# A change to a kernel

A Trainium2 kernel in Tile. Each change is traced through the code before it is run; then its result is given, and at the end why.

## The inputs

From the reference program:

~~~python
D_MODEL = 1024
BATCH = 1
SEQ = 1024
DEPTH = 1
DEC_BATCH = 8
DEC_SEQ = 4
PAST_LEN = 2048
PAGE_SIZE = 128
D_MIX = D_MODEL
D_CONV = D_MIX // 4
CONV_WIDTH = 31
H_HGRN = 4
DK_HGRN = 128
D_HGRN = D_MIX // 2
DV_HGRN = D_HGRN // H_HGRN
HGRN_CHUNK = 64
HEAD_DIM = 64
D_ATTN = D_MIX - D_CONV - D_HGRN
H_ATTN = D_ATTN // HEAD_DIM
KV_HEADS = 2
GROUP = H_ATTN // KV_HEADS
WINDOW = 128
ATTN_BLOCK = 128
NUM_BUCKETS = 32
MAX_DISTANCE = 128
D_FF = 4 * D_MODEL
N_MOD = 6
EPS = 1e-6
IN_SIZES = (D_CONV, D_CONV, H_HGRN * DK_HGRN, H_HGRN * DK_HGRN, D_HGRN, D_HGRN,
            D_ATTN, KV_HEADS * HEAD_DIM, KV_HEADS * HEAD_DIM)
IN_WIDTH = sum(IN_SIZES)
kernel_name = "hymba_conv_hgrn2_swa_adaln_step"
_drawn_inputs = setup_inputs
def setup_inputs(seed: int = 0) -> dict:
    key = jax.random.key(seed)
    ks = jax.random.split(key, 26)
    f32 = jnp.float32
    def nrm(k, shape, scale=1.0):
        return scale * jax.random.normal(k, shape, f32)
    w_buf = min(WINDOW, PAST_LEN)
    return {
        "x_prompt": nrm(ks[0], (BATCH, SEQ, D_MODEL)),
        "x_sample": nrm(ks[1], (DEC_BATCH, DEC_SEQ, D_MODEL)),
        "cache_conv": nrm(ks[2], (DEPTH, DEC_BATCH, CONV_WIDTH - 1, D_CONV), 0.5),
        "state_hgrn": nrm(ks[3], (DEPTH, DEC_BATCH, H_HGRN, DK_HGRN, DV_HGRN), 0.5),
        "cache_swa_k": nrm(ks[4], (DEPTH, DEC_BATCH, w_buf, KV_HEADS, HEAD_DIM)),
        "cache_swa_v": nrm(ks[5], (DEPTH, DEC_BATCH, w_buf, KV_HEADS, HEAD_DIM)),
        "c_prompt": nrm(ks[6], (BATCH, D_MODEL)),
        "c_sample": nrm(ks[7], (DEC_BATCH, D_MODEL)),
        "rel_bias": nrm(ks[8], (NUM_BUCKETS, H_ATTN), 0.5),
        "w_ada": nrm(ks[9], (DEPTH, D_MODEL, N_MOD * D_MODEL), 0.5 * D_MODEL ** -0.5),
        "b_ada": nrm(ks[10], (DEPTH, N_MOD * D_MODEL), 0.02),
        "norm_mix_g": 1 + nrm(ks[11], (DEPTH, D_MODEL), 0.05),
        "w_in": nrm(ks[12], (DEPTH, D_MODEL, IN_WIDTH), D_MODEL ** -0.5),
        "conv_w": nrm(ks[13], (DEPTH, CONV_WIDTH, D_CONV), CONV_WIDTH ** -0.5),
        "conv_b": nrm(ks[14], (DEPTH, D_CONV), 0.02),
        "conv_ln_g": 1 + nrm(ks[15], (DEPTH, D_CONV), 0.05),
        "conv_ln_b": nrm(ks[16], (DEPTH, D_CONV), 0.02),
        "hgrn_lb": nrm(ks[17], (DEPTH, H_HGRN * DK_HGRN), 0.5),
        "hgrn_norm_g": 1 + nrm(ks[18], (DEPTH, DV_HGRN), 0.05),
        "attn_sinks": nrm(ks[19], (DEPTH, H_ATTN), 0.5),
        "w_out": nrm(ks[20], (DEPTH, D_MIX, D_MODEL), D_MIX ** -0.5),
        "norm_mlp_g": 1 + nrm(ks[21], (DEPTH, D_MODEL), 0.05),
        "w_up": nrm(ks[22], (DEPTH, D_MODEL, D_FF), D_MODEL ** -0.5),
        "w_down": nrm(ks[23], (DEPTH, D_FF, D_MODEL), D_FF ** -0.5),
        "final_g": 1 + nrm(ks[24], (D_MODEL,), 0.05),
    }
def setup_inputs(seed=0):
    import zlib
    import numpy as np
    out = dict(_drawn_inputs(seed))
    spreads = {}
    factors = {'rel_bias': 16.349,
     'conv_b': 8.0,
     'conv_ln_g': 8.0,
     'conv_ln_b': 44.129,
     'hgrn_norm_g': 8.0,
     'attn_sinks': 64.0,
     'norm_mlp_g': 4.067}
    for name, (base, spread) in spreads.items():
        noise = np.random.default_rng([zlib.crc32(name.encode()), seed]).standard_normal(out[name].shape)
        drawn = base * np.exp(spread * noise) if base else spread * noise
        out[name] = __import__('jax').numpy.asarray(drawn.astype(out[name].dtype))
    for name, factor in factors.items():
        out[name] = (out[name] * factor).astype(out[name].dtype)
    return out
~~~

## The kernel

This version passes the check below. Parts that the changes do not touch are left out, as marked.

~~~python
from contextlib import ExitStack
import numpy as np
import concourse.bass as bass
import concourse.tile as tile
from concourse import mybir
from concourse.masks import make_identity
from concourse._compat import with_exitstack
F32 = mybir.dt.float32
F32R = mybir.dt.float32r
U8 = mybir.dt.uint8
AF = mybir.ActivationFunctionType
ALU = mybir.AluOpType
# ... lines 13 to 15 left out
P = 128
D = 1024
KD = D // P
NP = 1024
NB = 8
NI = 4
NS = NB * NI
T = NP + NS
CW = 352
NCH = T // CW
SP = NP - 2 * CW
FF = 4096
HT = T // 2
HC = HT // 2
SEQ = (2, 1, 6, 7, 4, 5, 3)
CONV = 31
EPS = 1e-6
NEG = -1e30
NC = 9
LW = 383
TZ = 32 * 384
@with_exitstack
def kernel_body(
# ... lines 39 to 45 stand in the diff
    cp = pool(ctx, name="cp", bufs=1)
    big = pool(ctx, name="big", bufs=1)
    rp = pool(ctx, name="rp", bufs=2)
    sm = pool(ctx, name="sm", bufs=2)
    dp = pool(ctx, name="dp", bufs=1, space=DRAM)
    wpool = pool(ctx, name="wpool", bufs=11)
    p1 = ExitStack()
    ps_o = pool(p1, name="ps_o", bufs=5, space=PSUM)
    ps_a = pool(p1, name="ps_a", bufs=1, space=PSUM)
    ps_g = pool(p1, name="ps_g", bufs=2, space=PSUM)
    hx = pool(p1, name="hx", bufs=1)
    hp = pool(p1, name="hp", bufs=7)
    vp = pool(p1, name="vp", bufs=1)
    load = nc.sync.dma_start
    store = nc.sync.dma_start
    mm = nc.tensor.matmul
    tr = nc.tensor.transpose
    stt = nc.vector.scalar_tensor_tensor
    ts = nc.vector.tensor_scalar
    tt = nc.vector.tensor_tensor
    vcopy = nc.vector.tensor_copy
    scopy = nc.scalar.copy
    act = nc.scalar.activation
    def psum(src, tag, shape):
        n = int(np.prod(shape[1:]))
        v = src.tile([P, 512], F32, tag=tag, name="ps" + tag)[: shape[0], :n]
        return v.rearrange("p (a b) -> p a b", b=shape[2]) if len(shape) == 3 else v
    pso = lambda shape: psum(ps_o, "o", shape)
    psg = lambda shape: psum(ps_g, "g", shape)
    pa_bank = ps_a.tile([P, 512], F32, name="pa_bank")
    def bc3(ap, n):
        return ap.unsqueeze(2).to_broadcast([ap.shape[0], ap.shape[1], n])
    def bcm(ap, n):
        return ap.unsqueeze(1).to_broadcast([ap.shape[0], n, ap.shape[1]])
    def v3(ap, b):
        return ap.rearrange("p (a b) -> p a b", b=b)
    def W(n=T, p=P):
        return wpool.tile([P, T], F32, tag="W", name="W")[:p, :n]
    def H(n=516, p=P):
        return hp.tile([P, 516], F32, tag="H", name="H")[:p, :n]
    def HR(n, p=P):
        return hp.tile([P, 516], F32R, tag="H", name="HR")[:p, :n]
    def S(n, p=P, tag=None):
        return sm.tile([P, n], F32, tag=tag or f"s{n}", name="s")[:p]
    cst = W(D, 9)
    load(cst[0:1, :], c_prompt)
    load(cst[1:9, :], c_sample)
    ident = cp.tile([P, P], F32, name="ident")
    make_identity(nc, ident)
    ones = cp.tile([P, P], F32, name="ones")
    nc.vector.memset(ones, 1.0)
    id32 = cp.tile([P, 32], F32, name="id32")
    for j in range(4):
        nc.vector.tensor_copy(id32[j * 32 : j * 32 + 32, :], ident[j * 32 : j * 32 + 32, j * 32 : j * 32 + 32])
    mhalf = cp.tile([P, 16], F32, name="mhalf")
    nc.vector.memset(mhalf, -0.5)
    big_m = big.tile([P, KD, T], F32, name="big_m")
    hh = hx.tile([P, KD, T], F32R, name="hh")
    hl = hx.tile([P, KD, T], F32R, name="hl")
    mod = cp.tile([P, 48, 9], F32, name="mod")
    s1 = cp.tile([P, KD, 9], F32, name="s1")
    s2 = cp.tile([P, KD, 9], F32, name="s2")
    xsp = dp.tile([P, KD, T], F32, name="xsp")
    def keep_clock(n):
        pw = pso([P, P])
        for _ in range(n):
            mm(pw, lhsT=ident, rhs=ident, start=True, stop=True)
    def rms_rstd(rstd, ss, inv):
        nc.gpsimd.tensor_scalar(out=rstd, in0=ss, scalar1=inv, scalar2=EPS, op0=ALU.mult, op1=ALU.add)
        nc.gpsimd.tensor_tensor(out=rstd, in0=rstd, in1=mhalf[: rstd.shape[0], : rstd.shape[1]], op=ALU.pow)
    def ring_load(parts, n):
        raw = rp.tile([P, D], F32, tag="wr", name="wr")
        for lo, hi, src in parts:
            load(v3(raw, n)[:, :, lo:hi], src)
        return raw
    def ring(parts, n, raw=None):
        raw = raw or ring_load(parts, n)
        wh = rp.tile([P, D], F32R, tag="wh", name="wh")
        wl = rp.tile([P, D], F32R, tag="wl", name="wl")
        scopy(wh, raw)
        tt(out=wl, in0=raw, in1=wh.bitcast(F32), op=ALU.subtract)
        return v3(wh, n), v3(wl, n)
    wcol = lambda w, n0, n1: w[0, :, n0:n1].rearrange("(k p) n -> p k n", p=P)
    def gemm(pt, wh, wl, order, rhs, c, first=True, last=True):
        for i, k in enumerate(order):
            a, b = rhs(k, c)
            mm(pt, lhsT=wh[:, k, :], rhs=a, start=(first and i == 0), stop=False)
            mm(pt, lhsT=wh[:, k, :], rhs=b, start=False, stop=False)
            mm(pt, lhsT=wl[:, k, :], rhs=a, start=False, stop=(last and i == len(order) - 1))
# ... lines 135 to 141 stand in the diff
    vec = lambda nm, i=0: vT[:, vo[nm] + i : vo[nm] + i + 1]
    nc.gpsimd.memset(cT, 0.0)
    pc = pso([P, KD, 9])
    for k in range(KD):
        tr(pc[:, k, :], cst[:, k * P : (k + 1) * P], ident[:9, :9])
    cth = v3(H(KD * 9), 9)
    act(cth, pc, AF.Tanh, scale=0.5)
    ts(out=cth, in0=cth, scalar1=0.5, scalar2=0.5, op0=ALU.mult, op1=ALU.add)
# ... lines 150 to 156 stand in the diff
    nc.vector.memset(tabl, 1.0)
    oneh = H(384, 33)
    masks = cp.tile([P, 5, 32], U8, name="masks")
    mraw = H(160)
    vo = {}
    def small_loads():
        load(fold, c_fold)
        load(brow, b_ada[0].rearrange("(a p) -> a p", p=P))
# ... lines 165 to 175 stand in the diff
            r += CONV
            yield
        load(tabl[0:32, :], rel_bias)
        load(oneh, c_onehot)
        yield
        load(snk, sinks[0:1, :].to_broadcast([P, 4]))
        for h in range(4):
            load(snr[h * 32 : h * 32 + 32, :], sinks[0:1, h : h + 1].to_broadcast([32, 1]))
            yield
        load(mraw, c_mask.rearrange("p a b -> p (a b)"))
        yield
    hlg = lambda ct: half[:, ct : ct + 1]
    hlb = lambda ct: half[:, 2 + ct : 3 + ct]
    hhg = half[:, 4:5]
    def ada_early(p):
        st = {}
        def load_raw(q):
            st[q] = W(D).rearrange("p (b k n) -> p b k n", b=2, k=2)
            for i in range(2):
                c0 = i * D + p * 256
                load(st[q][:, i], w_ada[0, q * 256 : (q + 1) * 256, c0 : c0 + 256].rearrange("(k p) n -> p k n", p=P))
        def unit(q):
            pa, pm = pa_bank[:, 0:256], v3(pa_bank[:, 256:292], 18)
            if q < 4:
                if q not in st:
                    load_raw(q)
                for j in range(4):
                    mm(pa[j * 32 : j * 32 + 32, :], lhsT=cT[:, q * 2 + j % 2, :], rhs=st[q][:, j // 2, j % 2, :], start=(q == 0), stop=(q == 3))
                if q == 3:
                    st["m"] = H(256)
                    scopy(st["m"], pa)
            else:
                for i in range(2):
                    mm(pm[:, i, :], lhsT=st["m"][:, i * P : (i + 1) * P], rhs=fold, start=True, stop=True)
                for i in range(2):
                    b = slice(i * 8 + p * 2, i * 8 + p * 2 + 2)
                    tt(out=mod[:, b, :], in0=pm[:, :, i * 9 : i * 9 + 9], in1=bc3(bT[:, b], 9), op=ALU.add)
        return [lambda q=q: unit(q) for q in range(5)], [lambda q=q: load_raw(q) for q in range(4)]
    def ada_block(B):
        pa, pm = pa_bank[:, 0:256], v3(pa_bank[:, 256:512], P)
        st = {}
        def unit(k):
            raw = rp.tile([P, D], F32, tag="ar", name="ar", bufs=1) if k % 2 == 0 else vp.tile([P, D], F32, tag="ar2", name="ar2", bufs=1)
            load(raw, w_ada[0, k * P : (k + 1) * P, B * D : (B + 1) * D])
            for j in range(4):
                mm(pa[j * 32 : j * 32 + 32, :], lhsT=cT[:, k, :], rhs=raw[:, j * 256 : (j + 1) * 256], start=(k == 0), stop=(k == KD - 1))
            if k == KD - 1:
                st["m"] = H(256)
                scopy(st["m"], pa)
        def last():
            for i in range(2):
                tr(pm[:, i, :], st["m"][:, i * P : (i + 1) * P], ident)
            for i in range(2):
                b = slice(B * 8 + i, B * 8 + 8, 2)
                tt(out=mod[:, b, :], in0=v3(pm[:, i, :], 32)[:, :, 0:9], in1=bc3(bT[:, b], 9), op=ALU.add)
        return [lambda k=k: (unit(k), unit(k + 1)) for k in range(0, KD, 2)] + [last]
    xts, dgs = {}, {}
    conv_s = [vp.tile([P, NB, 34], F32, name=f"as{ct}") for ct in range(2)]
    VT = lambda: vp.tile([P, T], F32, tag="V", name="V", bufs=3)
    def x_load(t):
        n = P if t < 8 else NS
        xts[t] = VT()[:n, :D] if t < 3 else W(D, n)
        load(xts[t], x_prompt[0, t * P : (t + 1) * P, :] if t < 8 else x_sample.rearrange("b i d -> (b i) d"))
    def x_tile(t):
        n = P if t < 8 else NS
        xt = xts[t]
        ss, rs = S(1, n, "xss"), S(1, n, "xrs")
        act(hh[:n, t % 2 * 4 : t % 2 * 4 + 4, 2 * CW : 2 * CW + 256], v3(xt, 256), AF.Square, accum_out=ss)
        rms_rstd(rs, ss, 1.0 / D)
        dgs[t] = conv_s[t % 4 // 2].rearrange("p a b -> p (a b)")[:n, t % 2 * P : t % 2 * P + n]
        nc.gpsimd.tensor_scalar(out=dgs[t], in0=ident[:n, :n], scalar1=rs, scalar2=None, op0=ALU.mult)
        for g in range(2):
            px = pso([P, 4, n])
            for k in range(4):
                kk = g * 4 + k
                tr(px[:, k, :], xt[:, kk * P : (kk + 1) * P], ident[:n, :n])
            (scopy if g == 0 and t % 2 else vcopy)(big_m[:, g * 4 : g * 4 + 4, t * P : t * P + n], px)
    def rstd_bc(c):
        pb = pso([P, CW])
        lo, hi = c * CW, (c + 1) * CW
        for t in range(NC):
            a, b = max(lo, t * P), min(hi, t * P + P)
            if a < b:
                dg = dgs[t]
                mm(pb[:, a - lo : b - lo], lhsT=ones[: dg.shape[0], :], rhs=dg[:, a - t * P : b - t * P], start=True, stop=True)
        return pb
    def mod_sample(sv, pb, s, sh, ks, eng=None):
# ... lines 263 to 265 left out
        b4 = lambda v: v[:, ks, 1:9].unsqueeze(3).to_broadcast([P, sv.shape[1], NB, NI])
# ... lines 267 to 272 left out
    def modulate(c, pb, s, sh, tmp, sv, k0=0, k1=KD, xh={}, eng=None):
# ... lines 274 to 278 left out
        for k in range(k0, k1 + 1):
# ... lines 280 to 294 left out
            if k > k0:
                v, hi, lo = v0[k - 1][:, :n], hh[:, k - 1, a].bitcast(F32), hl[:, k - 1, a]
# ... lines 297 to 306 left out
        stt(out=s1[:, a, :], in0=mod[:, 8 + 2 * i : 10 + 2 * i, :], scalar=1.0,
            in1=bc3(vT[:, vo["nmix"] + 2 * i : vo["nmix"] + 2 * i + 2], 9), op0=ALU.add, op1=ALU.mult)
# ... lines 309 to 325 left out
    def proj_units(parts, evac, key=None):
# ... lines 327 to 333 left out
        src = [(lo, hi, wcol(w_in, n0, n0 + hi - lo)) for lo, hi, n0 in parts]
# ... lines 335 to 338 left out
        def quarters(c):
            pt = (psg if c == 0 else pso)([P, CW])
# ... lines 341 to 346 left out
    def lazy(f):
        box = []
        def get():
            if not box:
                box.append(f())
            return box[0]
# ... lines 353 to 434 left out
        while not all(k in done for k in keys):
# ... lines 436 to 454 left out
        for _ in range(30):
# ... lines 456 to 467 left out
        ts(out=pr, in0=ap[:, 0:NP], scalar1=w(0), scalar2=vec("cb", ct), op0=ALU.mult, op1=ALU.add)
        ts(out=sa, in0=asm[:, :, 0:NI], scalar1=w(0), scalar2=vec("cb", ct), op0=ALU.mult, op1=ALU.add)
# ... lines 470 to 487 left out
    def s_conv_ln():
        yield from need("taps0", "taps1")
        for t in range(NC):
# ... lines 491 to 495 left out
            st, ag, rs = S(6, n, "bst"), S(2, n, "bag"), S(1, n, "brs")
# ... lines 497 to 502 left out
            pb = pso([P, 2, n])
# ... lines 504 to 527 left out
    def s_hgrn(h):
# ... lines 529 to 543 left out
        tt(out=Q[:, :NP], in0=Q[:, :NP], in1=f[:, :NP], op=ALU.mult)
# ... lines 545 to 608 left out
        for g in range(2):
            po = pso([P, 4, P])
            ss, rs = S(4, P, "oss"), S(4, P, "ors")
# ... lines 612 to 626 left out
        for g in range(2):
            pt = pso([P, 4 * P])
# ... lines 629 to 637 left out
    def s_hgrn_sample(p):
# ... lines 639 to 651 left out
        tt(out=As, in0=lev(), in1=bcm(ident[:NS, :NS], 2), op=ALU.mult)
        tt(out=q_, in0=q_, in1=f_, op=ALU.mult)
# ... lines 654 to 670 left out
        tt(out=kx[:, :, 1, :], in0=k_, in1=kh.bitcast(F32), op=ALU.subtract)
# ... lines 672 to 713 left out
        pt = pso([NS, 2, P])
        for i in range(2):
            mm(pt[:, i, :], lhsT=id32, rhs=osb[:, i, :], start=True, stop=True)
        ss, rs = S(2, NS, "pss"), S(2, NS, "prs")
# ... lines 718 to 721 left out
        tt(out=ob, in0=pt, in1=bc3(rs, P), op=ALU.mult)
# ... lines 723 to 733 left out
    def s_attn():
# ... lines 735 to 753 left out
        def soft(c, kv, psc):
# ... lines 755 to 760 left out
            nm, den = S(2, P, "nm"), S(2, P, "den")
# ... lines 762 to 807 left out
    def s_attn_sample():
# ... lines 809 to 824 left out
        tt(out=v3(ssc[:, :NP], P), in0=bcm(bs[:, 0:128], NB), in1=bc3(bmk, P), op=ALU.add)
        tt(out=v3(ssc[:, NP:T], NI), in0=bcm(bs[:, 128:132], NB), in1=bc3(bmk, NI), op=ALU.add)
# ... lines 827 to 845 left out
        nm, dn, ex, rc = (S(1, P, t) for t in ("snm", "sdn", "sex", "src"))
        nc.vector.reduce_max(out=nm, in_=ssc, axis=AX.X)
        ts(out=nm, in0=nm, scalar1=snr, scalar2=-1.0, op0=ALU.max, op1=ALU.mult)
        act(ssc, ssc, AF.Exp, bias=nm, accum_out=dn)
        act(ex, snr, AF.Exp, bias=nm)
        tt(out=dn, in0=dn, in1=ex, op=ALU.add)
        nc.vector.reciprocal(rc, dn)
        ts(out=ssc, in0=ssc, scalar1=rc, scalar2=None, op0=ALU.mult)
        yield
        osm = qsm
        for g in range(3):
# ... lines 857 to 866 left out
            scopy(pT[:w], pp[:w])
            yield
            pos = pso([P, 2, NS])
            for h in range(4):
                kv, pr = h // 2, h % 2
                d = slice(kv * 64, kv * 64 + 64)
                for i in range(n):
                    l = vc[:, i, d] if g < 2 else vas[:, d]
                    mm(pos[pr * 64 : pr * 64 + 64, kv, :], lhsT=l, rhs=pT[:w, i, h * 32 : h * 32 + 32],
# ... lines 876 to 882 left out
        scopy(big_m[:, 6:8, NP:T], osm)
# ... lines 884 to 886 left out
    with order:
        smalls = small_loads()
        rb = W()
        ada_e, ada_r = [], []
        for p in range(4):
            a, b = ada_early(p)
            ada_e.append(a)
            ada_r.append(b)
        xh = {}
        parts = [u[NCH + 1](c) for c in range(NCH) for u in u_cg]
        def small_step(n):
            for _ in range(n):
                next(smalls, None)
        def vec_step(dst, src, n):
            pv = pso([P, n])
            tr(pv, src, ident[:n, :n])
            scopy(dst, pv)
        def rb_step(c):
            scopy(rb[:, c * CW : (c + 1) * CW], rstd_bc(c))
        def xh_step(c):
            a = slice(c * CW, (c + 1) * CW)
            for k in range(3):
                if c == 0:
                    xh[k] = VT()
                tt(out=xh[k][:, a], in0=big_m[:, k, a], in1=rb[:, a], op=ALU.mult)
# ... lines 912 to 915 left out
        def mod_step(p, c):
            modulate(c, rb[:, c * CW : (c + 1) * CW], s1, 0, lambda: H(CW),
                     v3(H(2 * NS), NS) if c == NCH - 1 else None, 2 * p, 2 * p + 2, xh, nc.gpsimd)
# ... lines 919 to 935 left out
        vec_step(bT, brow, 48)
        x_load(5)
        small_step(2)
        x_load(6)
        small_step(2)
        u_cg[1][NCH + 2]()
        small_step(4)
        small_step(2)
        x_load(7)
        x_tile(0)
        x_tile(1)
        x_tile(2)
# ... lines 948 to 954 stand in the diff
        ada_step(0, 3)
        ada_step(0, 4)
        keep_clock(2)
        x_tile(3)
        ada_step(1, 0)
        u_cg[1][NCH]()
        mod_step(0, 0)
        next(parts[1], None)
        x_tile(4)
        x_tile(5)
        rb_step(1)
        next(parts[0], None)
# ... lines 967 to 1020 left out
        last_load = store(xsp[:, 4, :], big_m[:, 4, :])
    ctx.enter_context(tc.issue_after(last_load.ins))
    vcopy(masks, v3(mraw, 32))
    for k in (5, 0, 1, 6, 7, 2, 3):
        store(xsp[:, k, :], big_m[:, k, :])
    ts(out=half, in0=vT[:, vo["lg"] : vo["lg"] + 5], scalar1=0.5, scalar2=None, op0=ALU.mult)
    lb6 = cp.tile([P, 6, 4], F32, name="lb6")
    lbt, lbe, lbA, lbB, lbC, lbN = (lb6[:, i, :] for i in range(6))
    raw_lb = vT[:, vo["hlb"] : vo["hlb"] + 4]
    tt(out=lbt, in0=raw_lb, in1=raw_lb, op=ALU.subtract)
    act(lbe, lbt, AF.Exp)
    nc.vector.reciprocal(lbt, lbe)
    tt(out=lbe, in0=lbe, in1=lbt, op=ALU.mult)
    tt(out=lbt, in0=lbe, in1=lbe, op=ALU.subtract)
    ts(out=lbB, in0=lbt, scalar1=-0.5, scalar2=0.5, op0=ALU.mult, op1=ALU.add)
    tt(out=lbA, in0=lbt, in1=lbB, op=ALU.add)
    ts(out=lbC, in0=lbA, scalar1=-1.0, scalar2=1.0, op0=ALU.mult, op1=ALU.add)
    ts(out=lbN, in0=lbB, scalar1=-1.0, scalar2=None, op0=ALU.mult)
# ... lines 1039 to 1046 left out
    for B in range(2, 6):
        u = ada_block(B)
        ada_l.append(u[0] if prev is None else lambda f=prev, g=u[0]: (f(), g()))
        ada_l += u[1:-1]
        prev = u[-1]
    ada_l.append(prev)
    slots = list(range(3, len(dense) - 4))
    at = {}
    for i, u in enumerate(ada_l):
        at.setdefault(slots[int((i + 0.5) * len(slots) / len(ada_l))], []).append(u)
    plan = []
    for i, d in enumerate(dense):
        plan.append(d)
        plan += [(ada_w, u) for u in at.get(i, [])]
# ... lines 1061 to 1064 left out
    streams.append([s_values(), 0.5, 0.0])
# ... lines 1066 to 1077 left out
    env = {}
    ROLE = {2: "B", 1: "A", 6: "A", 7: "E", 4: "D", 5: "C", 3: "B"}
    BLOCK = {"A": (0, 0), "B": (1, 0), "C": (0, 1), "D": (1, 1)}
    UNITS = [(p, j) for p in SEQ for j in range(4)]
    def events(*pairs):
        ev = {}
        for key, us in pairs:
            for i, u in enumerate(us):
                ev.setdefault(u, []).append(key + (i,))
# ... lines 1087 to 1089 left out
    MID = (("S",), (0, 1, 3, 5)), (("L", 6), (1, 2, 4, 6)), (("M",), range(6, 10)), (("L", 7), range(7, 11)), (("X",), range(10, 14))
    EV_DOWN = events(*HEAD, *MID, *LATE, (("L", 3), range(20, 24)))
    EV_LAST = events(*HEAD, *MID, *LATE, (("L", 3), (17, 18, 19, 20)))
    EV_UP = events((("S",), (3, 4, 5, 6)), (("L", 6), (4, 5, 6, 7)), (("M",), (7, 7, 7, 8)), (("L", 7), (8, 8, 8, 9)),
                   (("X",), range(10, 14)), *LATE, (("L", 3), range(20, 24)))
    EV_READ = events(*[(("R", p), range(4 * a - 4, 4 * a)) for a, p in enumerate(SEQ)])
    def hv(buf, n, th):
        return buf[:, n, th * HT : (th + 1) * HT]
    def two(ap):
        return ap.rearrange("p (c w) -> p c w", c=2)
    def tmp():
        return env["nt"].tile([P, HT], F32, tag="t", name="t")
    class Phase:
        def __init__(self, w, row0, col0, ev, src=None, keep=False, a_at=(2, 4)):
# ... lines 1104 to 1109 stand in the diff
            kh, nh = BLOCK[role]
            for ch in range(2):
                t = v3(self.slots[role][ch], 256)
                c0 = self.col0 + nh * 512 + ch * 256
                r0 = self.row0 + kh * 512
                load(t, self.w[0, r0 : r0 + 512, c0 : c0 + 256].rearrange("(k p) n -> p k n", p=P))
                self.raw[role, ch] = t
        def w_sum(self, role, ch):
            if role == "E":
                self.raw["E", ch] = v3(self.slots["E"][ch], 256)
            r = {x: self.raw.get((x, ch)) for x in "ABCDE"}
            if role == "C":
                tt(out=r["C"], in0=r["C"], in1=r["D"], op=ALU.add)
            else:
                x = {"A": "C", "E": "D", "B": "B"}[role]
                tt(out=r[role], in0=r[x], in1=r["A"], op=ALU.subtract)
# ... lines 1126 to 1132 stand in the diff
            t, raw = self.wu[UNITS[u]]
            tt(out=t[:, 1], in0=raw, in1=t[:, 0].bitcast(F32), op=ALU.subtract)
        def rows(self, i):
            return [hv(self.src, kh * 4 + i, th) for kh in range(2) for th in range(2)]
        def sums(self, e):
            if e[0] not in "SM":
                return
            b11, b12, b21, b22 = self.rows(e[-1])
            if e[0] == "S":
                tt(out=b11, in0=b12, in1=b11, op=ALU.subtract)
                s = self.s[e[-1]] = tmp()
                tt(out=s, in0=b22, in1=b11, op=ALU.subtract)
            if e[0] == "M":
                tt(out=b12, in0=b22, in1=b12, op=ALU.subtract)
        def t_cast(self, e):
# ... lines 1148 to 1150 left out
            t = self.tt[p, i] = wpool.tile([P, 2, HT], F32R, tag="W", name="tu")
            if e[0] == "R":
                load(t.bitcast(F32), thd[p][i])
                return
            b11, b12, b21, b22 = self.rows(i)
            s = {2: b21, 1: b11, 6: self.s.get(i), 7: b12, 4: b21, 5: b11, 3: b22}[p]
            scopy(t[:, 0], s)
            self.s[p, i] = s
        def t_lo(self, e):
            if e[0] == "L":
# ... lines 1161 to 1163 left out
                if self.keep:
                    store(thd[p][i], t.bitcast(F32))
# ... lines 1166 to 1168 left out
        def part(self, out, p, j, i, lo, hi, fresh):
            w, t = self.wu[p, j][0], self.tt[p, i][:, :, lo:hi]
            mm(out, lhsT=w[:, 0, i], rhs=t[:, 0], start=fresh and i == 0, stop=False, skip_group_check=not fresh)
            mm(out, lhsT=w[:, 0, i], rhs=t[:, 1], start=False, stop=False, skip_group_check=not fresh)
            mm(out, lhsT=w[:, 1, i], rhs=t[:, 0], start=False, stop=i == 3, skip_group_check=not fresh)
        def product(self, ps, p, j, fresh):
            for c in range(2):
                for i in range(4):
                    self.part(ps[:, c * 512 : c * 512 + HC], p, j, i, c * HC, (c + 1) * HC, fresh)
        def product_rows(self, ps, p):
            for i in range(4):
                for j in range(4):
                    for c in range(2):
                        self.part(ps[j][:, c * 512 : c * 512 + HC], p, j, i, c * HC, (c + 1) * HC, False)
    thd = {p: [dp.tile([P, 2, HT], F32, name=f"th{p}{i}") for i in range(4)] for p in SEQ}
    def bank2():
        n = env["n"] = env.get("n", -1) + 1
        return env["ppA" if n % 4 < 2 else "ppB"].tile([P, 1024], F32, tag="pp", name="pp")
    def pv(ps):
        return v3(ps, 512)[:, :, :HC]
    pending = []
    def flush():
        for f in pending:
            f()
        pending.clear()
    def step(ph, nxt, u, at=lambda u, place: None, wide=False):
        q, v = (ph, u + 3) if u + 3 < 28 else (nxt, u + 3 - 28)
        if q is not None and (UNITS[v]) not in q.wu:
            q.w_cast(v)
        else:
            q = None
        evs = [(ph, e) for e in ph.ev.get(u, ())] + [(nxt, e) for e in (nxt.ev.get(u - 28, ()) if nxt else ())]
        for x, e in evs:
            x.t_cast(e)
        if not wide:
            flush()
        at(u, 1)
        if q is not None:
            q.w_lo(v)
        for x, e in evs:
            x.t_lo(e)
        for x, e in evs:
            x.sums(e)
        if wide:
            flush()
        for ch in range(2):
            for x, role, when in ((ph, "A", ph.a_at[ch]), (ph, "E", 8 + 2 * ch), (ph, "B", 13 + 2 * ch), (nxt, "C", 23 + ch)):
                if x is not None and u == when:
                    x.w_sum(role, ch)
        at(u, 2)
        if nxt is not None:
            for when, role in ((13, "A"), (16, "B"), (18, "C"), (21, "D")):
                if u == when:
                    nxt.w_load(role)
    def flow(ph, nxt, update, tail=None, rows=(), at=lambda u, place: None):
        ps = {}
        if nxt is not None:
            nxt.slots_from(ph)
        for u, (p, j) in enumerate(UNITS):
            if tail is not None and u == 20:
                tail(ph)
                return
            if p in (2, 1, 5):
                ps[j] = bank2()
            if p not in rows:
                ph.product(ps[j], p, j, p in (2, 1, 5))
            at(u, -1)
            if p in rows and j == 0:
                ph.w_cast(u + 3)
                ph.w_lo(u + 3)
                flush()
                ph.product_rows(ps, p)
            step(ph, nxt, u, at, p in rows)
            pending.append(lambda p=p, j=j, t=ps[j]: update(p, j, t))
# ... lines 1243 to 1247 left out
    def out_cast(i):
        raw = out_raw[out_seq[i][1]]
        wh = rp.tile([P, D], F32R, tag="wh", name="wh")
        wl = rp.tile([P, D], F32R, tag="wl", name="wl")
        scopy(wh, raw)
        out_w[i] = wh, wl, raw
    def out_lo(i):
        wh, wl, raw = out_w[i]
        tt(out=wl, in0=raw, in1=wh.bitcast(F32), op=ALU.subtract)
    def split_cast(th, k):
        t = wpool.tile([P, 2, HT], F32R, tag="W", name="tu") if th == 0 else ot.tile([P, 2, HT], F32R, name=f"ot{k}")
# ... lines 1259 to 1262 left out
        tt(out=t[:, 1], in0=hv(big_m, k, th), in1=t[:, 0].bitcast(F32), op=ALU.subtract)
    def out_product(i, ps):
        th = out_seq[i][0]
        wh, wl = (v3(x, P) for x in out_w[i][:2])
# ... lines 1267 to 1306 left out
    xr = xb.tile([P, KD, T], F32, name="xr")
# ... lines 1308 to 1315 left out
    ys = ysp.tile([P, KD, NS], F32, name="ys")
    nrm = rp.tile([P, D], F32, tag="ar", name="nrm", bufs=1)
# ... lines 1318 to 1324 left out
    stt(out=s2, in0=mod[:, 32:40, :], scalar=1.0, in1=bc3(vT[:, vo["nmlp"] : vo["nmlp"] + 8], 9), op0=ALU.add, op1=ALU.mult)
    x1d = dp.tile([P, KD, T], F32, name="x1d")
    WHERE = {2: (0, 0), 1: (0, 0), 6: (0, 1), 7: (1, 1), 4: (1, 0), 5: (1, 1), 3: (0, 1)}
    NPH = NP - HT
    s_ps = lambda ps: ps[:, 512 + NPH - HC : 512 + HC]
    def add_to(buf, p, j, ps, opened=False):
# ... lines 1331 to 1336 left out
    def gate(n, th, ps, g0):
        v = two(hv(xr, n, th))
        stt(out=v, in0=pv(ps), scalar=mod[:, g0 + n, 0:1], in1=v, op0=ALU.mult, op1=ALU.add)
    def bi(v):
        return v.rearrange("p k (b i) -> p k b i", i=NI)
    def b4(v):
        return v[:, :, 1:9].unsqueeze(3).to_broadcast([P, KD, NB, NI])
# ... lines 1344 to 1357 left out
    QB = HT // 6
    norm = {}
    def norm_sum(th):
        ps = norm["ps"] = bank2()
# ... lines 1362 to 1364 left out
    def norm_rstd():
        ss, rs = S(6, QB, "nss"), S(6, QB, "nrs")
# ... lines 1367 to 1369 left out
    def norm_diag():
        dg = v3(nrm[:QB, :HT], QB)
        tt(out=dg, in0=bcm(ident[:QB, :QB], 6), in1=bc3(norm["rs"], QB), op=ALU.mult)
        norm["dg"] = nrm[:QB, :HT]
    def norm_bc():
        ps, dg = norm["ps"], norm["dg"]
# ... lines 1376 to 1389 left out
    up.slots = {"B": w2[6:8], "A": w2[0:2], "C": w2[2:4], "D": wr, "E": w2[4:6]}
# ... lines 1391 to 1393 left out
    for i, (th, n) in enumerate(out_seq):
        ps = bank2()
# ... lines 1396 to 1403 left out
        flush()
# ... lines 1405 to 1420 left out
        for e in LEAD.get(i, ()):
            up.t_cast(e)
        for e in LEAD.get(i, ()):
# ... lines 1424 to 1430 left out
        for when, role in ((4, "B"), (9, "D"), (11, "A"), (12, "C")):
            if i == when:
                up.w_load(role)
        pending.append(lambda th=th, n=n, ps=ps: out_gate(th, n, ps))
        if i == 1:
            behind.close()
    def at_up0(u, place):
        if place == -1:
            if u == 0:
                flush()
                up.w_cast(2)
                tt(out=bi(ys), in0=bi(ys), in1=b4(mod[:, 16:24, :]), op=ALU.mult)
                tt(out=xr[:, :, NP:T], in0=ys, in1=xs, op=ALU.add)
                act(ys, xr[:, :, NP:T], AF.Square)
                out_acc(1, 7)
                nc.vector.tensor_reduce(out=acc[1][:, NPH:HT], in_=ys.rearrange("p k s -> p s k"), axis=AX.X, op=ALU.add)
                norm_sum(1)
                up.w_lo(2)
                for n in range(KD):
                    store(hv(x1d, n, 1), hv(xr, n, 1))
# ... lines 1451 to 1455 left out
        if place == 1:
            if u == 0:
                norm_rstd()
                tt(out=bi(xs), in0=bi(xr[:, :, NP:T]), in1=b4(s2), op=ALU.mult)
            if u == 2:
                sv = big_m[:, :, NP:T]
                tt(out=sv, in0=xs, in1=bcm(norm["rb"][:, NPH:HT], KD), op=ALU.mult)
                tt(out=bi(sv), in0=bi(sv), in1=b4(mod[:, 24:32, :]), op=ALU.add)
                norm_mod(1, 0, 4)
            if u == 3:
                norm_mod(1, 1, 5)
        if place == 2:
            if u in (3, 4):
                norm_mod(1, u - 1, u + 3)
    p2.close()
# ... lines 1471 to 1476 stand in the diff
    def up_update(ub):
        def f(p, j, ps):
            nh, th = WHERE[p]
            v = hv(ub, nh * 4 + j, th)
            if p == 4:
                act(two(v), pv(ps), AF.Relu)
                act(v, v, AF.Square)
                return
            add_to(ub, p, j, ps, opened=True)
            if p in (1, 5, 3):
                relu2(v)
        return f
    G2 = 40
    ysum = cT
    def at_up3(u, place):
        if place != 2:
            return
        if u == 0:
            for k in range(KD):
                load(hb[:, k, :], x1d[:, k, :])
        if u == 5:
            tt(out=bi(ys), in0=bi(xr[:, :, NP:T]), in1=b4(mod[:, G2 : G2 + 8, :]), op=ALU.mult)
            tt(out=ys, in0=ys, in1=hb[:, :, NP:T], op=ALU.add)
        if 6 <= u < 22:
            n, th = (u - 6) // 2, u % 2
            w = width(th)
            v = hv(xr, n, th)[:, :w]
            stt(out=v, in0=v, scalar=mod[:, G2 + n, 0:1], in1=hv(hb, n, th)[:, :w], op0=ALU.mult, op1=ALU.add)
    def last_update(p, j, ps):
        nh, th = WHERE[p]
# ... lines 1507 to 1596 stand in the diff
    n = np.maximum(n, 0)
    nf = np.maximum(n, 16).astype(np.float32)
    large = 16 + (np.log(nf / np.float32(16)) / np.float32(np.log(8.0)) * np.float32(16)).astype(np.int32)
    return np.where(n < 16, n, np.minimum(large, 31))
def _constants():
    s = np.arange(P)[:, None]
    s = s % 32
    t = np.arange(32)[None, :]
    mask = np.zeros((P, 5, 32), np.float32)
    for i in range(5):
        mask[:, i, :] = (((s >> i) ^ 1) == (t >> i)) & (((t >> i) & 1) == 1)
    onehot = np.zeros((33, 384), np.float32)
    for j in range(384):
        rel = 255 - j
        if 0 <= rel <= 128:
            onehot[int(_bucket(np.array(rel))), j] = 1.0
        else:
            onehot[32, j] = NEG
    row, col = np.arange(P)[:, None], np.arange(18)[None]
    fold = ((row % 32 == col % 9) & (row // 64 == col // 9)).astype(np.float32)
    rows = (np.arange(P) % 32) // 4
    bmask = np.where(rows[:, None] == np.arange(NB)[None], 0.0, NEG).astype(np.float32)
    bdiag = (np.arange(3 * NS)[:, None] % NS // NI == np.arange(NB)[None]).astype(np.float32)
    return dict(c_mask=mask, c_onehot=onehot, c_fold=fold, c_bmask=bmask, c_bdiag=bdiag,
                c_rep=np.tile(np.eye(4, dtype=np.float32), (1, 8)))
_INS = ["x_prompt", "x_sample", "cache_conv", "state_hgrn", "cache_swa_k", "cache_swa_v", "c_prompt", "c_sample",
# ... lines 1623 to 1629 stand in the diff
    from concourse.bass_utils import run_bass_kernel_spmd as _run
    nc = _bacc.Bacc("TRN2", target_bir_lowering=False, num_devices=1, dynamic_dma_scratch_size=2048)
    arrays, args = {}, []
    every = dict(inputs, **_constants())
    for name in _INS:
        a = np.ascontiguousarray(every[name])
        arrays[f"in_{name}_dram"] = a
        args.append(nc.dram_tensor(f"in_{name}_dram", a.shape, mybir.dt.from_np(a.dtype), kind="ExternalInput").ap())
    for i, shape in enumerate(_OUTS):
        args.append(nc.dram_tensor(f"out_{i}_dram", shape, F32, kind="ExternalOutput").ap())
# ... lines 1640 to 1643 stand in the diff
~~~

## The check

Each version is built for the chip and then run in the instruction-level simulator with its race detector on. The run must end, and the outputs must be finite and agree with the reference within bounds. A version can fail by a data race, a semaphore race, a deadlock, NaN or inf, wrong values, a read of memory that it has not written, or a refusal by the build. The simulator fills memory that was never written with NaN and refuses most reads of bytes that still belong to an earlier tile. Tile gives a tile its slot at its first write; tiles of one tag take their slots in the order in which the code first writes them, while other ready work may be reordered; a deadlock over slots is found when the kernel is built.

## Change 1, to the kernel above

~~~diff
--- before.py
+++ after.py
@@ -39,7 +39,7 @@
     ctx, tc, x_prompt, x_sample, cache_conv, state_hgrn, cache_k, cache_v, c_prompt, c_sample, rel_bias,
     w_ada, b_ada, norm_mix_g, w_in, conv_w, conv_b, conv_ln_g, conv_ln_b, hgrn_lb, hgrn_norm_g, sinks,
     w_out, norm_mlp_g, w_up, w_down, final_g, c_mask, c_onehot, c_fold, c_bmask, c_bdiag, c_rep,
-    y_prompt, y_sample, o_conv_p, o_conv_s, o_hg_p, o_hg_s, o_k_p, o_k_s, o_v_p, o_v_s,
+    y_t, o_conv_p, o_conv_s, o_hg_p, o_hg_s, o_k_p, o_k_s, o_v_p, o_v_s,
 ):
     nc = tc.nc
     pool = lambda st, **k: st.enter_context(tc.tile_pool(**k))
@@ -135,7 +135,7 @@
         return pt
     def hrhs(k, c):
         return hh[:, k, c * CW : (c + 1) * CW], hl[:, k, c * CW : (c + 1) * CW]
-    vT = cp.tile([P, 89], F32, name="vT")
+    vT = cp.tile([P, 97], F32, name="vT")
     bT = cp.tile([P, 48], F32, name="bT")
     cT = cp.tile([P, KD, 32], F32, name="cT")
     half = cp.tile([P, 5], F32, name="half")
@@ -150,7 +150,7 @@
     tt(out=cT[:, :, 0:9], in0=cth, in1=pc, op=ALU.mult)
     fold = cp.tile([P, 18], F32, name="fold")
     brow = H(P, 48)
-    vrow = H(P, 89)
+    vrow = H(P, 97)
     snk = cp.tile([P, 4], F32, name="snk")
     snr = cp.tile([P, 1], F32, name="snr")
     tabl = cp.tile([33, 4], F32, name="tabl")
@@ -165,11 +165,12 @@
         yield
         r = 0
         for nm, src, n in (("nmix", norm_mix_g, 8), ("nmlp", norm_mlp_g, 8), ("cb", conv_b, 2), ("lg", conv_ln_g, 2),
-                           ("lb", conv_ln_b, 2), ("hg", hgrn_norm_g, 1), ("hlb", hgrn_lb, 4)):
-            load(vrow[r : r + n, :], src[0].rearrange("(a p) -> a p", p=P))
+                           ("lb", conv_ln_b, 2), ("hg", hgrn_norm_g, 1), ("hlb", hgrn_lb, 4), ("fg", final_g, 8)):
+            load(vrow[r : r + n, :], (src if nm == "fg" else src[0]).rearrange("(a p) -> a p", p=P))
             vo[nm] = r
             r += n
-            yield
+            if nm != "hlb":
+                yield
         for ct in range(2):
             load(vrow[r : r + CONV, :], conv_w[0, :, ct * P : (ct + 1) * P])
             vo[f"cw{ct}"] = r
@@ -948,7 +949,7 @@
         rb_step(0)
         xh_step(0)
         u_cg[0][NCH]()
-        vec_step(vT, vrow, 89)
+        vec_step(vT, vrow, 97)
         ada_step(0, 0)
         ada_step(0, 1)
         ada_step(0, 2)
@@ -1104,6 +1105,7 @@
             self.w, self.row0, self.col0, self.ev = w, row0, col0, ev
             self.src, self.keep, self.a_at = src, keep, a_at
             self.slots, self.raw, self.wu, self.tt, self.s = {}, {}, {}, {}, {}
+            self.last = False
         def slots_from(self, q):
             self.slots = {"B": q.slots["A"], "A": q.slots["E"], "C": q.slots["D"], "D": q.slots["C"], "E": q.slots["B"]}
         def w_load(self, role):
@@ -1126,7 +1128,11 @@
         def w_cast(self, u):
             p, j = UNITS[u]
             raw = self.raw[ROLE[p], j // 2][:, :, j % 2 * P : j % 2 * P + P]
-            t = rp.tile([P, D], F32R, tag=("wh", "wl")[u % 2], name="wu").rearrange("p (s k n) -> p s k n", s=2, k=4)
+            if self.last and 24 <= u < 27:
+                t = wpool.tile([P, 2, HT], F32R, tag="W", name="wu")[:, :, :512].rearrange("p s (k n) -> p s k n", k=4)
+            else:
+                tag, bufs = (("wh", "wl")[u % 2], None) if u < 27 or not self.last else ("ar", 1)
+                t = rp.tile([P, D], F32R, tag=tag, name="wu", **({"bufs": bufs} if bufs else {})).rearrange("p (s k n) -> p s k n", s=2, k=4)
             scopy(t[:, 0], raw)
             self.wu[p, j] = t, raw
         def w_lo(self, u):
@@ -1471,6 +1477,7 @@
     hb = pool(ctx, name="hbp", bufs=1).tile([P, KD, T], F32, name="hb")
     ubuf = [hb, big_m] * 2
     dns = [Phase(w_down, g * D, 0, EV_DOWN if g + 1 < G8 else EV_LAST, src=ubuf[g]) for g in range(G8)]
+    dns[-1].last = True
     def relu2(v):
         act(v, v, AF.Relu)
         act(v, v, AF.Square)
@@ -1507,90 +1514,128 @@
         gate(nh * 4 + j, th, ps, G2)
         if p in (6, 7):
             scopy(ysum[:, nh * 4 + j, :], s_ps(ps))
-    def turn(t, pt):
-        n = P if t < 8 else NS
-        for k in range(KD):
-            tr(pt[:n, k * P : (k + 1) * P], xr[:, k, t * P : t * P + P] if t < 8 else ys[:, k, :], ident)
-    def final_sum(t, pt):
-        n = P if t < 8 else NS
-        yo = env["yo"].pop(0)[:n]
-        ss, rs = S(1, n, "fs1"), S(1, n, "frs")
-        act(yo, pt[:n], AF.Square, accum_out=ss)
-        rms_rstd(rs, ss, 1.0 / D)
-        return t, pt[:n], yo, rs
-    def final_out(t, pt, yo, rs):
-        if t < 4:
-            act(yo, pt, AF.Copy, scale=rs)
-            nc.gpsimd.tensor_tensor(out=yo, in0=yo, in1=env["fg"], op=ALU.mult)
-        else:
-            stt(out=yo, in0=pt, scalar=rs, in1=env["fg"][: yo.shape[0]], op0=ALU.mult, op1=ALU.mult)
-        store(y_prompt[0, t * P : (t + 1) * P, :] if t < 8 else y_sample.rearrange("b i d -> (b i) d"), yo)
+    fg = lambda n: vT[:, vo["fg"] + n : vo["fg"] + n + 1]
+    y_v = y_t.rearrange("(k p) t -> p k t", p=P)
+    def z_square(n):
+        act(hb[:, n, :HT], xr[:, n, :HT], AF.Square)
+        if n:
+            tt(out=hb[:, 0, :HT], in0=hb[:, 0, :HT], in1=hb[:, n, :HT], op=ALU.add)
+    def at_dn3(u, place):
+        if place != 2:
+            return
+        if 9 <= u <= 12:
+            z_square(u - 9)
+        if u == 17:
+            tt(out=bi(ysum), in0=bi(ysum), in1=b4(mod[:, G2 : G2 + 8, :]), op=ALU.mult)
+            tt(out=ys, in0=ys, in1=ysum, op=ALU.add)
+        if u in (18, 19):
+            z_square(u - 14)
+    def f_sum(srcs, view):
+        for b in range(view.shape[1]):
+            for i, s in enumerate(srcs):
+                mm(view[:, b, :], lhsT=s[:, b * QB : (b + 1) * QB], rhs=ones[:, 0:2], start=i == 0, stop=i == len(srcs) - 1)
+    def f_rstd(view):
+        m = view.shape[1]
+        ss, rs = S(6, QB, "nss")[:, :m], S(6, QB, "nrs")[:, :m]
+        ts(out=ss, in0=view[:, :, 0], scalar1=1.0 / D, scalar2=EPS, op0=ALU.mult, op1=ALU.add)
+        nc.gpsimd.tensor_tensor(out=rs, in0=ss, in1=mhalf[:QB, :m], op=ALU.pow)
+        return rs
+    def f_diag(rs):
+        m = rs.shape[1]
+        dg = tmp()[:QB, : m * QB]
+        tt(out=v3(dg, QB), in0=bcm(ident[:QB, :QB], m), in1=bc3(rs, QB), op=ALU.mult)
+        return dg
+    def f_bc(dst, dg):
+        mm(dst, lhsT=ones[:QB, :], rhs=dg, start=True, stop=True)
+    def f_out(n, lo, rb):
+        v = xr[:, n, lo : lo + HC]
+        stt(out=v, in0=v, scalar=fg(n), in1=rb, op0=ALU.mult, op1=ALU.mult)
+    def f_store(n0, n1, lo, hi, src=xr):
+        store(y_v[:, n0:n1, lo:hi], src[:, n0:n1, lo:hi])
     def last_tail(ph):
-        env["yo"] = [ph.slots[r][c] for r in "AEDCA" for c in range(2)]
-        fin = []
-        def both(j, ps):
-            for n in (4 + j, j):
-                gate(n, 1, ps, G2)
-            v = ysum.rearrange("p (h j) s -> p h j s", h=2)[:, :, j]
-            tt(out=v, in0=s_ps(ps).unsqueeze(1).to_broadcast([P, 2, NS]), in1=v, op=ALU.add)
-        for j in range(4):
-            ps = bank2()
-            ph.product(ps, 5, j, True)
-            step(ph, None, 20 + j)
-            pt = bank2()
-            turn(j, pt)
-            fin.append(final_sum(j, pt))
-            if j:
-                final_out(*fin[j - 1])
-            pending.append(lambda j=j, ps=ps: both(j, ps))
-        cut = 5 * P - HT
-        pa = [bank2() for _ in range(2)]
-        def first(j, ps):
-            v = xr[:, j, 5 * P : NP]
-            stt(out=v, in0=ps[:, : NP - 5 * P], scalar=mod[:, G2 + j, 0:1], in1=v, op0=ALU.mult, op1=ALU.add)
-            tt(out=ysum[:, j, :], in0=ps[:, NP - 5 * P :], in1=ysum[:, j, :], op=ALU.add)
-        def second(j, ps):
-            v = xr[:, j, HT : 5 * P]
-            stt(out=v, in0=ps, scalar=mod[:, G2 + j, 0:1], in1=v, op0=ALU.mult, op1=ALU.add)
-        for j in range(4):
-            ps = pa[j // 2][:, j % 2 * 512 : j % 2 * 512 + HT - cut]
+        ps, rs, dg = {}, {}, {}
+        at = lambda c: HT + c * HC
+        def update(c, p, j):
+            n = j + 4 if p == 5 else j
+            lo, w = at(c), HC - c * NS
+            v = xr[:, n, lo : lo + w]
+            stt(out=v, in0=ps[j][:, c * 512 : c * 512 + w], scalar=mod[:, G2 + n, 0:1], in1=v, op0=ALU.mult, op1=ALU.add)
+            if c:
+                t = S(NS, P, "yt")
+                tt(out=v3(t, NI), in0=v3(s_ps(ps[j]), NI), in1=bc3(mod[:, G2 + n, 1:9], NI), op=ALU.mult)
+                tt(out=xr[:, n, NP:T], in0=t, in1=ys[:, n, :], op=ALU.add)
+            act(hb[:, n, lo : lo + HC], xr[:, n, lo : lo + HC], AF.Square)
+            if n != 4 and (c, n) != (1, 3):
+                a = hb[:, 4, lo : lo + HC]
+                nc.gpsimd.tensor_tensor(out=a, in0=a, in1=hb[:, n, lo : lo + HC], op=ALU.add)
+        rb = lambda g: {"z0": ps[2][:, 512 : 512 + HC], "z1": ps[3][:, 512 : 512 + HC], "a": ps[1][:, :HC], "b": ps[3][:, :HC]}[g]
+        view = lambda t, o, m: v3(t[:QB, o + 300 : o + 300 + 2 * m], 2)
+        outs_z = {4: (4, 0), 5: (5, 0), 6: (6, 0), 7: (7, 0), 8: (4, 1), 9: (5, 1)}
+        outs_a = {11: (0,), 12: (1, 2), 13: (3,), 14: (4,)}
+        def beside(m):
+            if m == 0:
+                z_square(6)
+                z_square(7)
+            if m == 2:
+                f_sum([hb[:, 0, :HT]], view(ps[0], 512, 6))
+                rs["z"] = f_rstd(view(ps[0], 512, 6))
+            if m == 3:
+                dg["z"] = f_diag(rs["z"])
+                rz = env["rz"] = tmp()
+                for c in range(2):
+                    f_bc(rb(f"z{c}"), dg["z"][:, c * HC : (c + 1) * HC])
+                for c in range(2):
+                    scopy(rz[:, c * HC : (c + 1) * HC], rb(f"z{c}"))
+                for n in range(4):
+                    act(hb[:, n, :HT], xr[:, n, :HT], AF.Copy, scale=fg(n))
+                    nc.gpsimd.tensor_tensor(out=hb[:, n, :HT], in0=hb[:, n, :HT], in1=rz, op=ALU.mult)
+                    if n % 2:
+                        f_store(n - 1, n + 1, 0, HT, hb)
+            if 4 <= m < 8:
+                f_out(m, 0, rb("z0"))
+            if 6 <= m < 10:
+                f_out(m - 2, HC, rb("z1"))
+                if m % 2:
+                    f_store(m - 3, m - 1, 0, HT)
+            if m == 9:
+                f_sum([hb[:, 4, at(0) : at(1)]], view(ps[0], 0, 3))
+                rs["a"] = f_rstd(view(ps[0], 0, 3))
+            if m == 10:
+                dg["a"] = f_diag(rs["a"])
+                f_bc(rb("a"), dg["a"])
+            for n in outs_a.get(m, ()):
+                f_out(n, at(0), rb("a"))
+                if n in (1, 3):
+                    f_store(n - 1, n + 1, at(0), at(1))
+        for m, (c, p, j) in enumerate((c, p, j) for c in range(2) for p in (5, 3) for j in range(4)):
+            if (c, p) == (0, 5):
+                ps[j] = bank2()
             for i in range(4):
-                ph.part(ps, 3, j, i, cut, HT, True)
-            if j == 0:
-                step(ph, None, 24)
-                final_out(*fin[3])
-            flush()
-            pending.append(lambda j=j, ps=ps: first(j, ps))
-        pt = {t: bank2() for t in (5, 6)}
-        pb = bank2()
-        pt.update({t: bank2() for t in (7, 8, 4)})
-        fin = []
-        for j in range(4):
-            ps = pb[:, j * cut : (j + 1) * cut]
-            for i in range(4):
-                ph.part(ps, 3, j, i, 0, cut, True)
-            flush()
-            if j == 0:
-                tt(out=bi(ysum), in0=bi(ysum), in1=b4(mod[:, G2 : G2 + 8, :]), op=ALU.mult)
-                tt(out=ys, in0=ys, in1=ysum, op=ALU.add)
-            turn(5 + j, pt[5 + j])
-            fin.append(final_sum(5 + j, pt[5 + j]))
-            if j:
-                final_out(*fin[j - 1])
-            pending.append(lambda j=j, ps=ps: second(j, ps))
+                ph.part(ps[j][:, c * 512 : c * 512 + HC], p, j, i, c * HC, (c + 1) * HC, p == 5)
+            if m < 5:
+                step(ph, None, 20 + m)
+            else:
+                flush()
+            pending.append(lambda c=c, p=p, j=j: update(c, p, j))
+            beside(m)
         flush()
-        turn(4, pt[4])
-        fin.append(final_sum(4, pt[4]))
-        for f in fin[3:]:
-            final_out(*f)
+        f_sum([hb[:, n, at(1) : T] for n in (4, 3)], view(ps[2], 0, 3))
+        rs["b"] = f_rstd(view(ps[2], 0, 3))
+        for n in (5, 6, 7):
+            f_out(n, at(0), rb("a"))
+        f_store(4, 8, at(0), at(1))
+        dg["b"] = f_diag(rs["b"])
+        f_bc(rb("b"), dg["b"])
+        for n in range(KD):
+            f_out(n, at(1), rb("b"))
+            if n % 2:
+                f_store(n - 1, n + 1, at(1), T)
     for g in range(G8):
         nxt = ups[g + 1] if g + 1 < G8 else None
         flow(ups[g], dns[g], up_update(ubuf[g]), rows=(6,) if g == 0 else (),
              **({0: dict(at=at_up0), G8 - 1: dict(at=at_up3)}.get(g, {})))
         if g == G8 - 1:
-            env["fg"] = rp.tile([P, D], F32, tag="ar", name="fg", bufs=1)
-            load(env["fg"], final_g.rearrange("(o d) -> o d", o=1).to_broadcast([P, D]))
-            flow(dns[g], None, last_update, tail=last_tail)
+            flow(dns[g], None, last_update, tail=last_tail, at=at_dn3)
         else:
             flow(dns[g], nxt, lambda p, j, ps, o=g == 0: add_to(xr, p, j, ps, opened=o))
 def _bucket(n):
@@ -1623,7 +1668,7 @@
         "rel_bias", "w_ada", "b_ada", "norm_mix_g", "w_in", "conv_w", "conv_b", "conv_ln_g", "conv_ln_b", "hgrn_lb",
         "hgrn_norm_g", "attn_sinks", "w_out", "norm_mlp_g", "w_up", "w_down", "final_g",
         "c_mask", "c_onehot", "c_fold", "c_bmask", "c_bdiag", "c_rep"]
-_OUTS = [(1, 1024, 1024), (8, 4, 1024), (1, 1, 30, 256), (1, 8, 30, 256), (1, 1, 4, 128, 128), (1, 8, 4, 128, 128),
+_OUTS = [(D, T), (1, 1, 30, 256), (1, 8, 30, 256), (1, 1, 4, 128, 128), (1, 8, 4, 128, 128),
          (1, 1, 128, 2, 64), (1, 8, 128, 2, 64), (1, 1, 128, 2, 64), (1, 8, 128, 2, 64)]
 def kernel(**inputs):
     import concourse.bacc as _bacc
@@ -1640,4 +1685,6 @@
     with tile.TileContext(nc, schedule_with_timeline_sim=True) as tc:
         kernel_body(tc, *args)
     r = _run(nc, [arrays], core_ids=[0])
-    return tuple(r.results[0][f"out_{i}_dram"] for i in range(len(_OUTS)))
+    y, *rest = (r.results[0][f"out_{i}_dram"] for i in range(len(_OUTS)))
+    y = np.ascontiguousarray(y.T)
+    return (y[:NP].reshape(1, NP, D), y[NP:].reshape(NB, NI, D), *rest)
~~~

### Trace

1. The hunks in order.
- Signature: `y_prompt, y_sample` become `y_t`.
- `vT` and `vrow` go from 89 to 97. `final_g` is loaded as `"fg"`, and the yield after `"hlb"` is dropped.
- `vec_step(vT, vrow, 97)`.
- `Phase.last` is added. `w_cast` sends units 24 to 26 of the last phase to `wpool` tag `"W"`, and unit 27 to `rp` tag `"ar"`.
- The token-major ending is replaced by a feature-major one in `xr`, `hb`, `ys`, `ysum`, four two-bank PSUM tiles, `tmp()`, and `S` tags `nss`, `nrs`, `yt`.
- The broadcast `fg` load goes and `at=at_dn3` is added.
- `_OUTS` has one (D, T) output, which the host transposes.

2. Vector table. Rows are 8+8+2+2+2+1+4 = 27, plus 8 = 35, plus 2·31 = 97. `final_g` has one dimension and the conditional avoids `src[0]`, so `(a p) -> a p` gives 8 by 128. One yield is removed after `hlb` and one comes after `fg`, so `small_step` counts keep their meaning. The `cw` rows go through `vo`, and `lg..hg` stay contiguous for `half`. The transpose uses `ident[:97,:97]` and 97 PSUM columns. This is sound.

3. Weight tiles. Can units 20 to 23 survive, now that `(c, p)` runs (0,5),(0,3),(1,5),(1,3)? Unit 20 is `wh`, 21 `wl`, 22 `wh`, 23 `wl`, with two slots each: exactly four tiles, last read at m=11. Unit 24 is cast in `step(ph, None, 21)`, then 25, 26 and 27 in steps 22, 23 and 24. None of those takes `wh` or `wl`, so no slot cycle forms there. Unit 27 takes `"ar"`; its previous holder `nrm` served the earlier norm, and the `fg` tile that used the tag is removed.

4. `wpool` has 11 slots. Live in the tail are `tt[5,0..3]` (read to m=11), `tt[3,0..3]` (read to m=15) and three `wu` tiles: 4+4+3 = 11. `tt[4,*]` was last read at unit 19, before unit 24's first write in step 21. `tt[3,3]` is cast in step 20 and precedes it. The count is exactly full. An extra long-lived `W` tile would deadlock, but none shows in the printed lines; the slots of `w2` and `wr` come from left-out lines. The view `[:, :, :512]` splits as 4·128 inside a 528 row, and `w[:, s, i]` is [P,128].

5. Algebra of the tail. p=5 starts a fresh group and its value goes to n=j+4. p=3 accumulates on it, and P5+P3 goes to n=j. This agrees with `WHERE` (1,1) and (0,1). For c=0, columns are 528 to 791, w=264. For c=1, lo=792 and w=232, ending at 1024. Samples use `s_ps`, columns 744 to 775 of the tile, 32 wide.

6. Samples. `ysum` is filled at p=6 (n 0..3) and p=7 (n 4..7). Unit 15's update is flushed in step 16, and `at_dn3` folds it into `ys` at u=17. p=4 is th=0 and adds no samples. Then `xr[:, n, NP:T] = t + ys[:, n, :]`, with P5 reaching n=4..7 and P5+P3 reaching n=0..3. The accumulated junk in those `xr` columns is overwritten before the square reads it.

7. First-half squares. p=1 finishes rows 0..3 with unit 7's flush in step 8; squares run at u=9..12. Row 4 (unit 16) is flushed in step 17 and squared at 18; row 5 is flushed at 18 and squared at 19. Rows 6 and 7 are squared in `beside(0)`, after step 20 flushed unit 19. `hb` was last read as x1 in `at_up3`, and `dns[3].src` is `big_m`, so `hb` is free scratch.

8. Second-half sums. Update order for n is 4,5,6,7,0,1,2,3, so `hb[:,4]` is written before anything is added. For c=0, n=3 is flushed at m=8 and `f_sum` comes at m=9. For c=1, n=3 is not added, and the final sum takes rows 4 and 3. There is no double count.

9. PSUM reuse. The z view is `ps[0]` columns 812 to 823 at m=2; that bank's c=1 group opens at m=8. z0 sits in `ps[2]` bank 1, last read at m=7, reopened at m=10. z1 sits in `ps[3]` bank 1, last read at m=9, reopened at m=11. The a view is in `ps[0]` bank 0 at m=9, after its c=0 update was flushed at m=5. `rb("a")` is `ps[1]` bank 0 at m=10, update flushed at m=6. The b view and `rb("b")` use `ps[2]` and `ps[3]` bank 0, both finished.

10. Could a `start=True` of `f_sum` fall between P5 and P3 of a bank? The Trainium skill's PSUM page says such a start clears the written-bits of the whole bank in the touched quadrants, so P3 would then overwrite P5. In program order bank 0 of `ps[0]` has P5 at m=0, P3 at m=4, `f_sum` at m=9. Bank 1 has `f_sum` at m=2, P5 at m=8, P3 at m=12. No start falls between. The columns are disjoint, but the bank-level tracker keeps two TensorE accesses of one tile's bank in queue order, and matmuls complete in program order. All writes start at row group 0, so no differing row tiles meet.

11. Norm shapes. QB=88; 528=6·88 and 264=3·88. `view[:, b, :]` is [88,2] from lhsT [128,88] and `ones[:, 0:2]`. `f_diag` gives [88, m·88], and `ones[:88,:]` spreads it to 128 rows. The pow on GpSimd reads SBUF only, since `ts` moved PSUM to `ss` on Vector. `f_out` has one PSUM input, `in1=rb`. The GpSimd product reads `rz`, an SBUF copy. All operands are legal.

12. `tmp()` slots. `dg["z"]` ends at `f_bc`, before `rz` is first written; `dg["a"]` and `dg["b"]` follow serially. Even a single slot would not form a cycle among these tiles of the tail.

13. Coverage. Columns 0:528: rows 0..3 are stored from `hb` at m=3, rows 4,5 at m=7, rows 6,7 at m=9. Columns 528:792: rows 0,1 at m=12, 2,3 at m=13, 4..7 after the loop. Columns 792:1056: four pairs at the end. Each store follows its `f_out` calls. `outs_z` is unused.

14. Host. Arguments are one `y_t` plus eight, and `_OUTS` has nine entries. `y.T` is (1056,1024), and rows 1024 on are in (b i) order as loaded.

15. Space. `yt` adds two small tiles and `vT` 32 bytes, while `fs1` and `frs` go. The total cannot be formed from the printed lines.

16. Weighing. No printed line leads to a failure. The riskiest accesses are the exactly full `W` tag and the stat columns sharing banks with accumulators. The first is closed by `tt[4,*]` ending at unit 19, the second by `f_sum` falling outside every P5 to P3 interval. The forecast is a pass, with leftover risk in unseen slot holders and space.

Verdict before the run: it passes the check (chance of passing: 83 in 100).

### Result

The version passed the check. It also gave the right result on a Trainium2 chip.

## Why change 1 passed

A near version deadlocked:

~~~text
DeadlockException: Deadlock detected!
Tile wu_14096 (needed by I-14097, InstTensorCopy from kernel.py::1130) is waiting for a slot of tag 'wh' of pool 'rp' (bufs=2); all of that tag's slots are held by wu_13975, wu_14047.
If the tiles on a line above must be live at the same time, raise bufs= for their tag or give some of them another tag.
  line 1678, in kernel: with tile.TileContext(nc, schedule_with_timeline_sim=True) as tc:
~~~

From that version to this one (the hunks that bear on the fault; one other is left out):

~~~diff
--- before.py
+++ after.py
@@ -1105,4 +1106,5 @@
             self.src, self.keep, self.a_at = src, keep, a_at
             self.slots, self.raw, self.wu, self.tt, self.s = {}, {}, {}, {}, {}
+            self.last = False
         def slots_from(self, q):
             self.slots = {"B": q.slots["A"], "A": q.slots["E"], "C": q.slots["D"], "D": q.slots["C"], "E": q.slots["B"]}
@@ -1127,5 +1129,9 @@
             p, j = UNITS[u]
             raw = self.raw[ROLE[p], j // 2][:, :, j % 2 * P : j % 2 * P + P]
-            t = rp.tile([P, D], F32R, tag=("wh", "wl")[u % 2], name="wu").rearrange("p (s k n) -> p s k n", s=2, k=4)
+            if self.last and 24 <= u < 27:
+                t = wpool.tile([P, 2, HT], F32R, tag="W", name="wu")[:, :, :512].rearrange("p s (k n) -> p s k n", k=4)
+            else:
+                tag, bufs = (("wh", "wl")[u % 2], None) if u < 27 or not self.last else ("ar", 1)
+                t = rp.tile([P, D], F32R, tag=tag, name="wu", **({"bufs": bufs} if bufs else {})).rearrange("p (s k n) -> p s k n", s=2, k=4)
             scopy(t[:, 0], raw)
             self.wu[p, j] = t, raw
@@ -1472,4 +1478,5 @@
     ubuf = [hb, big_m] * 2
     dns = [Phase(w_down, g * D, 0, EV_DOWN if g + 1 < G8 else EV_LAST, src=ubuf[g]) for g in range(G8)]
+    dns[-1].last = True
     def relu2(v):
         act(v, v, AF.Relu)
@@ -1534,7 +1541,7 @@
         nc.gpsimd.tensor_tensor(out=rs, in0=ss, in1=mhalf[:QB, :m], op=ALU.pow)
         return rs
-    def f_diag(rs, o):
+    def f_diag(rs):
         m = rs.shape[1]
-        dg = nrm[:QB, o : o + m * QB]
+        dg = tmp()[:QB, : m * QB]
         tt(out=v3(dg, QB), in0=bcm(ident[:QB, :QB], m), in1=bc3(rs, QB), op=ALU.mult)
         return dg
@@ -1574,5 +1581,5 @@
                 rs["z"] = f_rstd(view(ps[0], 512, 6))
             if m == 3:
-                dg["z"] = f_diag(rs["z"], 0)
+                dg["z"] = f_diag(rs["z"])
                 rz = env["rz"] = tmp()
                 for c in range(2):
@@ -1595,5 +1602,5 @@
                 rs["a"] = f_rstd(view(ps[0], 0, 3))
             if m == 10:
-                dg["a"] = f_diag(rs["a"], HT)
+                dg["a"] = f_diag(rs["a"])
                 f_bc(rb("a"), dg["a"])
             for n in outs_a.get(m, ()):
@@ -1618,5 +1625,5 @@
             f_out(n, at(0), rb("a"))
         f_store(4, 8, at(0), at(1))
-        dg["b"] = f_diag(rs["b"], 0)
+        dg["b"] = f_diag(rs["b"])
         f_bc(rb("b"), dg["b"])
         for n in range(KD):
~~~

The weight tiles are the tightest place. The tail now runs all of c=0 before c=1, so the p=5 tiles of units 20 to 23 are read at m=0..3 and again at m=8..11. Units 20 and 22 fill both `wh` slots, and 21 and 23 fill both `wl` slots. Unit 24 is cast in `step(ph, None, 21)` and first read at m=4, ahead of m=8 on TensorE's in-order matmul stream.

The near version still cast it with `tag=("wh", "wl")[u % 2]`. Its message has `wu_14096` waiting for `wh` while `wu_13975` and `wu_14047` hold both slots. By the order of the casts these are units 24, 20 and 22, since unit 24 is the first `wh` tile cast while both earlier ones still have a second read to come. The holders cannot be released until m=8 and m=10, which stand behind the m=4 matmul that needs unit 24: a cycle.

`if self.last and 24 <= u < 27` sends three tiles to `"W"`, where 4 `tt[5]`, 4 `tt[3]` and 3 `wu` make 11 of 11 slots. Unit 27 goes to `"ar"`, whose one slot `nrm` holds. Moving `f_diag` to `tmp()` ends the tail's use of `nrm`.

In the kernel before the change, `ph.product(ps, 5, j, True)` finished both halves at once, freeing each tile. The deciding rule, that a tile waits for a slot until a holder is released, comes from the message. That issued matmuls start and complete in program order comes from the Trainium skill's TensorE page; that the build kept m=4 ahead of m=8 is inferred from the code order and the deadlock.

The trace in hindsight. Step 3 decided it: units 20 to 23 fill the four `wh`/`wl` slots until m=11, and units 24 to 27 avoid both tags. Its remark on `nrm` also holds, since `f_diag` no longer uses that tile. Step 4's 11 of 11 recounts correctly. So do the bank times of step 9, the start order of step 10 and the store coverage of step 13. Step 4 left the holders `w2` and `wr` open, and step 15 left the space total open; the pass settles both for this build. Step 6 can be followed in `last_update`, which is printed in full; step 7 rests on the value of `G8`, which is not printed.

To carry over. When a loop is reordered so that weight tiles are read in two passes, count each tag's slots over the longer lifetime, and check whether the next tile of that tag is needed by a matmul issued before the holders' last read.
